# Reworked kernel opening: first pre-norm, transposes and first FFN chunk issued by a dedicated routine, with plan, loads and constants moved to match

A Trainium2 kernel in Tile, reviewed for correctness before it was run.

## The reference

~~~python
import math
import jax, jax.numpy as jnp
from jax import lax
import numpy as np
D_MODEL = 1024
BATCH = 1
SEQ = 256
DEPTH = 2
HEAD_DIM = 64
ROT_DIM = HEAD_DIM // 4
ROPE_THETA = 500000.0
DIFF_HEADS = 4
DIFF_VDIM = 2 * HEAD_DIM
SB_HEADS = 8
MOBA_HEADS = 8
MOBA_BLOCK = 256
MOBA_TOPK = 3
MOBA_Q_CHUNK = 64
Q_BLOCK = 128
FFN_DIM = 2816
NORM_EPS = 1e-6
DIFF_QK_W = DIFF_HEADS * 2 * HEAD_DIM
DIFF_W = DIFF_HEADS * DIFF_VDIM
SB_W = SB_HEADS * HEAD_DIM
MOBA_W = MOBA_HEADS * HEAD_DIM
IN_SIZES = (DIFF_QK_W, DIFF_QK_W, DIFF_W, SB_W, SB_W, SB_W, MOBA_W, MOBA_W, MOBA_W, D_MODEL, D_MODEL, D_MODEL)
IN_W = 3 * (DIFF_QK_W + DIFF_QK_W // 2) + 3 * SB_W + 3 * MOBA_W - 3 * (DIFF_QK_W // 2) + 3 * D_MODEL - 3 * DIFF_QK_W + DIFF_QK_W * 2 + DIFF_W
kernel_name = "hybrid_diff_stickbreak_moba_macaron"
def rms_norm(x, gain):
    xf = x.astype(jnp.float32)
    y = xf * lax.rsqrt(jnp.mean(xf * xf, axis=-1, keepdims=True) + NORM_EPS)
    return (y * gain.astype(jnp.float32)).astype(x.dtype)
def swiglu(x, wg, wu, wd):
    return (jax.nn.silu(x @ wg) * (x @ wu)) @ wd
def rope_tables(seq_len):
    pos = jnp.arange(seq_len, dtype=jnp.float32)
    inv_freq = ROPE_THETA ** (-jnp.arange(0, ROT_DIM, 2, dtype=jnp.float32) / ROT_DIM)
    ang = pos[:, None] * inv_freq[None, :]
    return jnp.cos(ang), jnp.sin(ang)
def partial_rope(x, cos, sin):
    half = ROT_DIM // 2
    c = cos.astype(x.dtype)
    s = sin.astype(x.dtype)
    x1 = x[..., :half]
    x2 = x[..., half:ROT_DIM]
    return jnp.concatenate([x1 * c - x2 * s, x2 * c + x1 * s, x[..., ROT_DIM:]], axis=-1)
def split_heads(t, n_heads):
    b, s, _ = t.shape
    return t.reshape(b, s, n_heads, -1).transpose(0, 2, 1, 3)
def merge_heads(t):
    b, h, s, d = t.shape
    return t.transpose(0, 2, 1, 3).reshape(b, s, h * d)
def sweep_blocks(fn, n_blocks):
    out = lax.map(fn, jnp.arange(n_blocks))
    n, b, h, blk, d = out.shape
    return out.transpose(1, 2, 0, 3, 4).reshape(b, h, n * blk, d)
def diff_attention(q, k, v, lam, cos, sin):
    seq = q.shape[3]
    q = partial_rope(q, cos, sin)
    k = partial_rope(k, cos, sin)
    scale = HEAD_DIM ** -0.5
    kpos = jnp.arange(seq)
    lam = lam.astype(jnp.float32)
    def block(i):
        q0 = i * Q_BLOCK
        qb = lax.dynamic_slice_in_dim(q, q0, Q_BLOCK, axis=3)
        logits = jnp.einsum('bhmqd,bhmkd->bhmqk', qb, k).astype(jnp.float32) * scale
        qpos = q0 + jnp.arange(Q_BLOCK)
        causal = kpos[None, :] <= qpos[:, None]
        p = jax.nn.softmax(jnp.where(causal, logits, -jnp.inf), axis=-1)
        w = p[:, :, 0] - lam * p[:, :, 1]
        return jnp.einsum('bhqk,bhkd->bhqd', w.astype(v.dtype), v)
    return sweep_blocks(block, seq // Q_BLOCK)
def stick_breaking_attention(q, k, v):
    seq = q.shape[2]
    scale = HEAD_DIM ** -0.5
    kpos = jnp.arange(seq)
    def block(i):
        q0 = i * Q_BLOCK
        qb = lax.dynamic_slice_in_dim(q, q0, Q_BLOCK, axis=2)
        z = jnp.einsum('bhqd,bhkd->bhqk', qb, k).astype(jnp.float32) * scale
        qpos = q0 + jnp.arange(Q_BLOCK)
        strict = kpos[None, :] < qpos[:, None]
        log_keep = jnp.where(strict, jax.nn.log_sigmoid(-z), 0.0)
        shifted = jnp.concatenate([log_keep[..., 1:], jnp.zeros_like(log_keep[..., :1])], axis=-1)
        log_surv = lax.cumsum(shifted, axis=3, reverse=True)
        w = jnp.where(strict, jnp.exp(jax.nn.log_sigmoid(z) + log_surv), 0.0)
        return jnp.einsum('bhqk,bhkd->bhqd', w.astype(v.dtype), v)
    return sweep_blocks(block, seq // Q_BLOCK)
def moba_attention(q, k, v, cos, sin):
    b, h, seq, hd = q.shape
    q = partial_rope(q, cos, sin)
    k = partial_rope(k, cos, sin)
    nb = -(-seq // MOBA_BLOCK)
    pad = nb * MOBA_BLOCK - seq
    kp = jnp.pad(k, ((0, 0), (0, 0), (0, pad), (0, 0)))
    vp = jnp.pad(v, ((0, 0), (0, 0), (0, pad), (0, 0)))
    kblk = kp.reshape(b, h, nb, MOBA_BLOCK, hd)
    vblk = vp.reshape(b, h, nb, MOBA_BLOCK, hd)
    kmean = jnp.mean(kblk, axis=3)
    topk = min(MOBA_TOPK, nb)
    scale = hd ** -0.5
    blk_ids = jnp.arange(nb)
    gather = jax.vmap(jax.vmap(lambda a, idx: a[idx]))
    def chunk(i):
        q0 = i * MOBA_Q_CHUNK
        qb = lax.dynamic_slice_in_dim(q, q0, MOBA_Q_CHUNK, axis=2)
        qpos = q0 + jnp.arange(MOBA_Q_CHUNK)
        own = q0 // MOBA_BLOCK
        gate = jnp.einsum('bhqd,bhnd->bhqn', qb, kmean).astype(jnp.float32)
        gate = jnp.where(blk_ids < own, gate, -jnp.inf)
        _, idx = lax.top_k(gate, topk)
        ksel = gather(kblk, idx)
        vsel = gather(vblk, idx)
        past_ok = jnp.arange(topk) < own
        lp = jnp.einsum('bhqd,bhqrkd->bhqrk', qb, ksel).astype(jnp.float32) * scale
        lp = jnp.where(past_ok[:, None], lp, -jnp.inf).reshape(b, h, MOBA_Q_CHUNK, topk * MOBA_BLOCK)
        kown = lax.dynamic_slice_in_dim(kp, own * MOBA_BLOCK, MOBA_BLOCK, axis=2)
        vown = lax.dynamic_slice_in_dim(vp, own * MOBA_BLOCK, MOBA_BLOCK, axis=2)
        lo = jnp.einsum('bhqd,bhkd->bhqk', qb, kown).astype(jnp.float32) * scale
        own_pos = own * MOBA_BLOCK + jnp.arange(MOBA_BLOCK)
        lo = jnp.where(own_pos[None, :] <= qpos[:, None], lo, -jnp.inf)
        p = jax.nn.softmax(jnp.concatenate([lp, lo], axis=-1), axis=-1)
        pp = p[..., :topk * MOBA_BLOCK].reshape(b, h, MOBA_Q_CHUNK, topk, MOBA_BLOCK).astype(v.dtype)
        po = p[..., topk * MOBA_BLOCK:].astype(v.dtype)
        return (jnp.einsum('bhqrk,bhqrkd->bhqd', pp, vsel)
                + jnp.einsum('bhqk,bhkd->bhqd', po, vown))
    return sweep_blocks(chunk, seq // MOBA_Q_CHUNK)
def hybrid_mixer(h, w_in, w_diff_o, w_sb_o, w_moba_o, w_out,
                 lq1, lk1, lq2, lk2, diff_g, lambda_init, cos, sin):
    b, s, _ = h.shape
    proj = h @ w_in
    offsets = np.cumsum(IN_SIZES)[:-1].tolist()
    (dq, dk, dv, sq, sk, sv, mq, mk, mv, g_diff, g_sb, g_moba) = jnp.split(proj, offsets, axis=-1)
    dq = dq.reshape(b, s, DIFF_HEADS, 2, HEAD_DIM).transpose(0, 2, 3, 1, 4)
    dk = dk.reshape(b, s, DIFF_HEADS, 2, HEAD_DIM).transpose(0, 2, 3, 1, 4)
    lam = (jnp.exp(jnp.sum(lq1.astype(jnp.float32) * lk1.astype(jnp.float32)))
           - jnp.exp(jnp.sum(lq2.astype(jnp.float32) * lk2.astype(jnp.float32))) + lambda_init)
    a_out = diff_attention(dq, dk, split_heads(dv, DIFF_HEADS), lam, cos, sin)
    a_out = merge_heads(rms_norm(a_out, diff_g) * (1.0 - lambda_init))
    b_out = merge_heads(stick_breaking_attention(split_heads(sq, SB_HEADS),
                                                 split_heads(sk, SB_HEADS),
                                                 split_heads(sv, SB_HEADS)))
    c_out = merge_heads(moba_attention(split_heads(mq, MOBA_HEADS),
                                       split_heads(mk, MOBA_HEADS),
                                       split_heads(mv, MOBA_HEADS), cos, sin))
    merged = (jax.nn.sigmoid(g_diff) * (a_out @ w_diff_o)
              + jax.nn.sigmoid(g_sb) * (b_out @ w_sb_o)
              + jax.nn.sigmoid(g_moba) * (c_out @ w_moba_o))
    return merged @ w_out
def setup_inputs(seed: int = 0) -> dict:
    key = jax.random.key(seed)
    ks = jax.random.split(key, 24)
    f32 = jnp.float32
    def nrm(k, shape, fan_in):
        return jax.random.normal(k, shape, f32) * (fan_in ** -0.5)
    def gain(k, shape):
        return 1.0 + 0.02 * jax.random.normal(k, shape, f32)
    L, D = DEPTH, D_MODEL
    return {
        "x": jax.random.normal(ks[0], (BATCH, SEQ, D), f32),
        "w_in": nrm(ks[1], (L, D, IN_W), D),
        "w_diff_o": nrm(ks[2], (L, DIFF_W, D), DIFF_W),
        "w_sb_o": nrm(ks[3], (L, SB_W, D), SB_W),
        "w_moba_o": nrm(ks[4], (L, MOBA_W, D), MOBA_W),
        "w_out": nrm(ks[5], (L, D, D), D),
        "lam_q1": 0.1 * jax.random.normal(ks[6], (L, HEAD_DIM), f32),
        "lam_k1": 0.1 * jax.random.normal(ks[7], (L, HEAD_DIM), f32),
        "lam_q2": 0.1 * jax.random.normal(ks[8], (L, HEAD_DIM), f32),
        "lam_k2": 0.1 * jax.random.normal(ks[9], (L, HEAD_DIM), f32),
        "diff_norm_g": gain(ks[10], (L, DIFF_VDIM)),
        "ffn1_wg": nrm(ks[11], (L, D, FFN_DIM), D),
        "ffn1_wu": nrm(ks[12], (L, D, FFN_DIM), D),
        "ffn1_wd": nrm(ks[13], (L, FFN_DIM, D), FFN_DIM),
        "ffn2_wg": nrm(ks[14], (L, D, FFN_DIM), D),
        "ffn2_wu": nrm(ks[15], (L, D, FFN_DIM), D),
        "ffn2_wd": nrm(ks[16], (L, FFN_DIM, D), FFN_DIM),
        "g_ffn1_pre": gain(ks[17], (L, D)),
        "g_ffn1_post": gain(ks[18], (L, D)),
        "g_mix_pre": gain(ks[19], (L, D)),
        "g_mix_post": gain(ks[20], (L, D)),
        "g_ffn2_pre": gain(ks[21], (L, D)),
        "g_ffn2_post": gain(ks[22], (L, D)),
    }
def reference(x, w_in, w_diff_o, w_sb_o, w_moba_o, w_out, lam_q1, lam_k1, lam_q2, lam_k2,
              diff_norm_g, ffn1_wg, ffn1_wu, ffn1_wd, ffn2_wg, ffn2_wu, ffn2_wd,
              g_ffn1_pre, g_ffn1_post, g_mix_pre, g_mix_post, g_ffn2_pre, g_ffn2_post):
    cos, sin = rope_tables(x.shape[1])
    for l in range(DEPTH):
        lambda_init = 0.8 - 0.6 * math.exp(-0.3 * l)
        x = x + 0.5 * rms_norm(swiglu(rms_norm(x, g_ffn1_pre[l]), ffn1_wg[l], ffn1_wu[l], ffn1_wd[l]),
                               g_ffn1_post[l])
        mixed = hybrid_mixer(rms_norm(x, g_mix_pre[l]), w_in[l], w_diff_o[l], w_sb_o[l], w_moba_o[l],
                             w_out[l], lam_q1[l], lam_k1[l], lam_q2[l], lam_k2[l], diff_norm_g[l],
                             lambda_init, cos, sin)
        x = x + rms_norm(mixed, g_mix_post[l])
        x = x + 0.5 * rms_norm(swiglu(rms_norm(x, g_ffn2_pre[l]), ffn2_wg[l], ffn2_wu[l], ffn2_wd[l]),
                               g_ffn2_post[l])
    return x
_drawn_inputs = setup_inputs
def setup_inputs(seed=0):
    import zlib
    import numpy as np
    out = dict(_drawn_inputs(seed))
    spreads = {}
    factors = {'lam_q2': 3.227,
     'diff_norm_g': 3.524,
     'g_ffn1_post': 3.798,
     'g_mix_post': 2.82,
     'g_ffn2_pre': 4.358,
     'g_ffn2_post': 18.982}
    for name, (base, spread) in spreads.items():
        noise = np.random.default_rng([zlib.crc32(name.encode()), seed]).standard_normal(out[name].shape)
        drawn = base * np.exp(spread * noise) if base else spread * noise
        out[name] = __import__('jax').numpy.asarray(drawn.astype(out[name].dtype))
    for name, factor in factors.items():
        out[name] = (out[name] * factor).astype(out[name].dtype)
    return out
~~~

## The kernel before

This version passed the check below.

Parts that the change does not touch are left out, as marked.

~~~python
import itertools
import math
from contextlib import ExitStack
import concourse.bass as bass
import concourse.tile as tile
from concourse import mybir
from concourse._compat import with_exitstack
F32 = mybir.dt.float32
F32R = mybir.dt.float32r
BF16 = mybir.dt.bfloat16
AF = mybir.ActivationFunctionType
ALU = mybir.AluOpType
AX = mybir.AxisListType
PSUM = bass.MemoryType.PSUM
P = 128
D = 1024
KD = D // P
SEQ = 256
NT = SEQ // P
L = 2
FF = 2816
FC = 256
NFC = FF // FC
HEADS = 8
HD = 64
ROT = 16
EPS = 1e-6
BIG = 1.0e30
BLK = 2048
FFN_BLKS = 3 * NFC
IN_CHUNKS = 15
MIX_BLKS = 2 * IN_CHUNKS + 6 + 4
LAYER_BLKS = 2 * FFN_BLKS + MIX_BLKS
HALF = BLK // 2
W_BUFS = 5
RAW_BUFS = 5
AHEAD = 3
WARM = 15
CONSTANTS = 24
START = 5
SOON = 200
DMA_SUMS = ()
REST_HEADS, REST_GATE, REST_FFN = 6, 3, 4
REST_STICK, REST_STICK_EXP, REST_DIFF, REST_MOBA, REST_MAPS, REST_NORM = 9, 4, 5, 7, 4, 7
HALVES = (slice(0, D // 2), slice(D // 2, D))
C_ID, C_MS, C_MZ, C_TRI, C_ONE, C_ROPE = 0, 128, 256, 384, 512, 640
C_W = C_ROPE + NT * 2 * ROT
class Stream:
    def __init__(self, nc, wall, raw, wp, uses):
        self.nc, self.wall, self.raw, self.wp = nc, wall, raw, wp
        self.uses, self.now = uses, 0
        self.last = {k: n for n, k in enumerate(uses)}
        self.items = list(dict.fromkeys(k for k in uses if k is not None))
        self.first = {}
        for n, k in enumerate(uses):
            self.first.setdefault(k, n)
        self.ready, self.raws, self.held = {}, {}, 0
        self.ops, self.blocks, self.thirds = [], [], {}
        for k in self.items:
            if not isinstance(k, int) and "T3" in DMA_SUMS:
                self.thirds[k[1][1]] = k[1][3]
            self.ops += [(k, op) for op in self.recipe(k)]
            for blk in self.loads(k):
                self.blocks.append(blk)
        self.done = self.loaded = 0
    def loads(self, k):
        if isinstance(k, int):
# ... lines 68 to 70 left out
    def recipe(self, k):
        if isinstance(k, int):
            n = 4 if self.first[k] == 0 else 2
            return [("split", k, c, (k,) if c == n - 1 else (), n) for c in range(n)]
        name, (b11, b12, b21, b22) = k
        at, plus, free = {"B11": (b11, None, ()), "T1": (b11, b12, ()), "B21": (b21, None, ()),
                          "T2": (b11, b22, ()), "B22": (b22, None, ()),
                          "T3": (b12, b22, (b12, b22)), "T4": (b11, b21, (b11, b21))}[name]
        ops = [("add", at, plus, c) for c in range(2)] if plus is not None and name not in DMA_SUMS else []
        ops += [("split", at, c, free if c else (), 2) for c in range(2)]
        after = {"B11": ("T1", b11, b12), "T1": ("T2", b11, b22), "T2": ("T4", b11, b21)}.get(name)
        if after and after[0] in DMA_SUMS:
            ops += [("dma", *after[1:])]
        return ops
    def load(self, most=RAW_BUFS):
        while self.loaded < len(self.blocks) and len(self.raws) < most:
            i = self.blocks[self.loaded]
            w = self.raws[i] = self.raw.tile([P, BLK], F32, tag="raw", name=f"raw{i}")
            step = BLK // 4 if self.loaded == 0 else BLK
            for c in range(0, BLK, step):
                self.nc.sync.dma_start(w[:, c:c + step], self.wall[i, :, c:c + step])
            self.loaded += 1
            if i in self.thirds:
                self.add_by_dma(i, self.thirds[i])
    def add_by_dma(self, at, plus):
        self.nc.gpsimd.dma_start(self.raws[at], self.wall[plus], accum_op=ALU.add)
    def room(self, k):
        return k in self.ready or len(self.live()) < W_BUFS - self.held
    def live(self):
        return [i for i in self.ready if self.last[i] >= self.now]
    def hold(self):
        assert len(self.live()) < W_BUFS, self.now
        return [self.wp.tile([P, BLK], F32R, tag="w" + c, name=f"held{c}{self.now}") for c in ("hi", "lo")]
    def step(self):
# ... lines 105 to 109 left out
        elif op[0] == "add":
            c = slice(op[3] * HALF, (op[3] + 1) * HALF)
            nc.vector.tensor_add(self.raws[op[1]][:, c], self.raws[op[1]][:, c], self.raws[op[2]][:, c])
        else:
            _, at, n, free, of = op
            if k not in self.ready:
                self.ready[k] = [self.wp.tile([P, BLK], F32R, tag="w" + c, name=f"w{c}{len(self.ready)}")
                                 for c in ("hi", "lo")]
            c = slice(n * BLK // of, (n + 1) * BLK // of)
            hi, lo = (a[:, c] for a in self.ready[k])
            w = self.raws[at][:, c]
            nc.scalar.activation(hi, w, AF.Copy)
            nc.vector.tensor_sub(lo, w, hi.bitcast(F32))
            for f in free:
                del self.raws[f]
        self.done += 1
        self.load()
    def ahead(self, most):
        while self.done < len(self.ops) and most > 0:
            k = self.ops[self.done][0]
            if self.first[k] > self.now + AHEAD or not self.room(k):
                return
            self.step()
            most -= 1
    def get(self, k):
        while k not in self.ready or (self.done < len(self.ops) and self.ops[self.done][0] == k):
            self.step()
        return self.ready[k]
@with_exitstack
def trunk(ctx: ExitStack, tc, x, wall, gpre, gpost, lamv, dgain, cst, out):
    nc = tc.nc
    cp = ctx.enter_context(tc.tile_pool(name="const", bufs=1))
    raw = ctx.enter_context(tc.tile_pool(name="raw", bufs=RAW_BUFS))
    wp = ctx.enter_context(tc.tile_pool(name="w", bufs=W_BUFS))
    sp = ctx.enter_context(tc.tile_pool(name="act", bufs=2))
    ps = ctx.enter_context(tc.tile_pool(name="ps", bufs=2, space=PSUM))
    tr_tags = itertools.cycle(("tr", "z"))
    z_taken = []
    def tr_tile(shape, name, tag=None):
        return ps.tile(shape, F32, tag=tag or ("tr" if z_taken else next(tr_tags)), name=name, bufs=1)
    warm = cp.tile([P, 1], F32, tag="warm", name="warm")
    nc.gpsimd.memset(warm, 0.0)
    nc.scalar.activation(warm, warm, AF.Silu)
    row = sp.tile([1, D], F32, tag="t4", name="row", bufs=4)
    ident = cp.tile([P, P], F32, tag="ident", name="ident")
    xs = [cp.tile([P, D], F32, tag=f"x{t}", name=f"x{t}") for t in range(NT)]
    nc.scalar.dma_start(row, gpre[:1, :])
    for h in (0, D // 2):
        nc.sync.dma_start(xs[0][:, h:h + D // 2], x[:P, h:h + D // 2])
    nc.sync.dma_start(ident, cst[:, C_ID:C_ID + P])
    zero = sp.tile([P, 512], BF16, tag="tok", name="zero", bufs=4)
    nc.vector.memset(zero, 0.0)
    ones = cp.tile([1, P], F32, tag="ones", name="ones")
    nc.gpsimd.memset(ones, 1.0)
    gains = {("pre", 0): ps.tile([P, D], F32, tag="acc", name="gpre0")}
    for c in HALVES:
        nc.tensor.matmul(gains["pre", 0][:, c], ones, row[:, c], start=True, stop=True)
    idle = ps.tile([P, 512], F32, tag="gu", name="idle")
    for _ in range(WARM):
        nc.tensor.matmul(idle, zero[:, :P], zero, start=True, stop=True)
    def gain(kind, i):
        if (kind, i) not in gains:
            src = gpre if kind == "pre" else gpost
            g = sp.tile([P, D], F32, tag="gain", name=f"g{kind}{i}", bufs=2)
            nc.sync.dma_start(g, bass.AP(tensor=src.tensor, offset=src.offset + i * D,
                                         ap=[[0, P], [1, D]]))
            gains[kind, i] = g
        return gains[kind, i]
    plan = program()
    w = Stream(nc, wall, raw, wp, [k for _, k in plan if k is not None])
    w.load(1)
    nc.sync.dma_start(xs[1], x[P:, :])
    w.load(3)
    dg = cp.tile([P, L], F32, tag="dg", name="dg")
    nhalf = cp.tile([P, 4], F32, tag="nhalf", name="nhalf")
    nc.gpsimd.memset(nhalf, -0.5)
    def rstd_of(ssq, k, name, tag="rstd", eps=EPS):
        r = sp.tile([P, k], F32, tag=tag, name=name, bufs=4)
        nc.vector.tensor_scalar(r, ssq[0], eps, *ssq[1:] or [None], op0=ALU.add,
                                **({"op1": ALU.add} if ssq[1:] else {}))
        nc.gpsimd.tensor_tensor(r, r, nhalf[:, :k], op=ALU.pow)
        return r
    def sumsq(src, junk, name, scale):
        s = sp.tile([P, 1], F32, tag="ssq", name=name + "s", bufs=4)
# ... lines 194 to 204 left out
    def start(task):
        next(task)
        side.append(task)
        return task
    def finish(task):
        for _ in task:
            pass
    def soon():
        return tc.high_priority(offset=SOON)
    def pair(nk, name, tag, bufs):
        if nk == 2:
            both = sp.tile([P, 2, nk, P], F32R, tag=tag, name=name, bufs=bufs)
            return [both[:, 0], both[:, 1]]
        if tag == "xT":
            return [sp.tile([P, nk, P], F32R, tag=tag + c, name=name + c, bufs=bufs) for c in "hl"]
        return [sp.tile([P, nk, P], F32R, tag=tag, name=name + c, bufs=bufs) for c in "hl"]
    def split_T(src, dst, a, n, name, keep=None):
        hi, lo = (d[:, a:a + n] for d in dst[:2])
        pt = tr_tile([P, 4, P], name, "tr" if name[0] == "f" and n == 2 else None)
        for k in range(n):
            nc.tensor.transpose(pt[:, k, :], src[:, (a + k) * P:(a + k + 1) * P], ident)
        with soon():
            nc.scalar.activation(hi, pt[:, :n], AF.Copy)
            nc.vector.tensor_sub(lo, pt[:, :n], hi.bitcast(F32))
        if keep is not None:
            later.append((keep[:, a:a + n], pt[:, :n]))
            if not starting:
                kept()
    later, starting = [], []
    def kept():
        with soon():
            while later:
                o, x = later.pop(0)
                nc.scalar.activation(o, x, AF.Copy)
    def split_T_later(src, dst, a, n, name, ticks):
        yield from rest(ticks)
        split_T(src, dst, a, n, name)
    xg, quads = {}, {}
    def normed(t, i, between=None):
        with soon():
            xg[t] = sp.tile([P, D], F32, tag="t4", name=f"xg{i}{t}", bufs=4)
            r = rstd_of([sumsq(xs[t][:, c], xg[t][:, c], f"n{i}{t}{n}", D ** -0.5) for n, c in enumerate(HALVES)],
                        1, f"n{i}{t}r", "rpre")
            for c in HALVES:
                if between:
                    between()
                nc.vector.scalar_tensor_tensor(xg[t][:, c], xs[t][:, c], r, gain("pre", i)[:, c],
                                               op0=ALU.mult, op1=ALU.mult)
    def prenorm(t, i, name):
        src = xg.pop(t)
        quads[t] = sp.tile([P, KD, P], F32, tag="t4", name=name + "q", bufs=4)
        xT = pair(KD, name + "T", "xT", NT)
        yield xT
        for a in (0, 4):
            split_T(src, xT, a, 4, f"{name}p{a}", quads[t])
            yield
    def postnorm(t, acc, i, scale, name, times=1.0):
        y = sp.tile([P, D], F32, tag="t4", name=name + "y", bufs=4)
        junk = sp.tile([P, D], F32, tag="t4", name=name + "j", bufs=4)
        g = gain("post", i)
        with soon():
            f = D ** -0.5 / scale
            r = rstd_of([sumsq(acc[:, c], junk[:, c], f"{name}{n}", f) for n, c in enumerate(HALVES)],
                        1, name + "r", eps=EPS * (times / scale) ** 2)
            for c in HALVES:
                nc.vector.tensor_mul(y[:, c], acc[:, c], g[:, c])
        for c in HALVES:
            with soon():
                nc.vector.scalar_tensor_tensor(xs[t][:, c], y[:, c], r, xs[t][:, c],
                                               op0=ALU.mult, op1=ALU.add)
                if i + 1 == 3 * L:
                    nc.scalar.dma_start(out[t * P:(t + 1) * P, c], xs[t][:, c])
        if i + 1 < 3 * L:
            normed(t, i + 1)
        yield
        yield
    def mm3(o, xT, k, wblk, kk, width, first, last, **kw):
        xh, xl = xT
        wh, wl = (b.rearrange("p (k n) -> p k n", n=width) for b in wblk)
        for n in range(0, width, 512):
            nc.tensor.matmul(o[:, n:n + 512], xh[:, k, :], wh[:, kk, n:n + 512],
                             start=first, stop=False, **kw)
            nc.tensor.matmul(o[:, n:n + 512], xh[:, k, :], wl[:, kk, n:n + 512],
                             start=False, stop=False, **kw)
        for n in range(0, width, 512):
            nc.tensor.matmul(o[:, n:n + 512], xl[:, k, :], wh[:, kk, n:n + 512],
                             start=False, stop=last, **kw)
    def block(o, left, k, first, last):
        wb = w.get(k)
        for kk in range(4):
            mm3(o, left, kk, wb, kk, 512, first and kk == 0, last and kk == 3,
                skip_group_check=True)
            if kk % 2:
                tick()
        yield
    def wide(acc, xT, k0, j, first, last):
        wb = w.get(j)
        if last:
            for c in HALVES:
                for kk in range(2):
                    wh, wl = (b.rearrange("p (k n) -> p k n", n=D)[:, kk, c] for b in wb)
                    for x, y in ((0, wh), (0, wl), (1, wh)):
                        nc.tensor.matmul(acc[:, c], xT[x][:, k0 + kk, :], y, start=False,
                                         stop=kk == 1 and x == 1)
                tick()
            return
        for kk in range(2):
            mm3(acc, xT, k0 + kk, wb, kk, D, first and kk == 0, last and kk == 1)
            tick()
    class Lanes:
        def __init__(self, i, j):
            self.i, self.j, self.nm = i, j, f"{'fm'[i % 3 == 1]}{i}"
            self.xT, self.S, self.acc, self.hs, self.o, self.c, self.begin, self.end = ({} for _ in range(8))
        def pre(self, t, a):
            if not a:
                self.begin[t] = prenorm(t, self.i, f"{self.nm}{t}")
                self.xT[t] = next(self.begin[t])
            next(self.begin[t])
        def sums(self, t=None, held=None):
            (a11, a12), (a21, a22) = ([quads[t][:, k:k + 4] for k in (0, 4)] for t in range(2))
            for n, o, x, op, y in (("1", a22, a21, ALU.subtract, a22), ("2", a22, a22, ALU.subtract, a11),
                                   ("3", a11, a11, ALU.subtract, a21), ("4", a12, a12, ALU.add, a22)):
                nc.vector.tensor_tensor(o, x, y, op=op)
                if held:
                    hi, lo = self.S[n] = [b.rearrange("p (n k q) -> p n k q", n=4, k=4)[:, int(n) - 1]
                                          for b in held]
                else:
                    hi, lo = self.S[n] = pair(4, f"{self.nm}S{n}", "k2", 8)
                nc.scalar.activation(hi, o, AF.Copy)
                nc.vector.tensor_sub(lo, o, hi.bitcast(F32))
            quads.clear()
        def left(self, n):
            if n in "14":
                t = 0 if n == "1" else 1
                return [b[:, 4 * t:4 * t + 4] for b in self.xT[t]]
            if n == "2":
                return [b[:, 4:] for b in self.xT[0]]
            return self.S[{"5": "1", "6": "2", "7": "3", "3": "4"}[n]]
        def part(self, t, hb):
            return [b[:, 4 * hb:4 * hb + 4] for b in self.xT[t]]
        def seven(self, n, c, k):
            bank = {"1": "X", "2": "X", "5": "Z", "3": "Z"}.get(n, "Y")
            o, q = self.o, self.c
            if n in "156":
                tag = "z" if bank == "Z" else "gu"
                o[bank] = ps.tile([P, 512], F32, tag=tag, name=f"{self.nm}c{c}{bank}",
                                  bufs=1 if bank == "Z" else 2)
# ... lines 352 to 384 left out
    class FFN(Lanes):
        def pre(self, t, a):
            super().pre(t, a)
            if t and a:
                self.sums()
        def tmp(self, c, cell):
            return sp.tile([P, 512], F32, tag="tok" if cell == "11" else "mg", name=f"{self.nm}c{c}h{cell}",
                           bufs=4)
        def complete(self, cell, c, gu, h):
            t, n = int(cell[0]) - 1, int(cell[1]) - 1
            self.act(t, c + n, gu, h)
        def act(self, t, c, gu, h):
            with soon():
                nc.scalar.activation(h[:, :FC], gu[:, :FC], AF.Silu)
# ... lines 399 to 402 left out
        def up(self, t, c, hb, k):
            if hb == 0:
                self.o[t] = ps.tile([P, 512], F32, tag="gu", name=f"{self.nm}{t}gu{c}")
            for _ in block(self.o[t], self.part(t, hb), k, hb == 0, hb == 1):
                pass
            if hb:
                h = sp.tile([P, 512], F32, tag="tok", name=f"{self.nm}{t}h{c}", bufs=4)
                self.act(t, c, self.o[t], h)
        def down(self, t, c, k):
            if c == 0:
                self.acc[t] = ps.tile([P, D], F32, tag="acc", name=f"{self.nm}{t}acc")
# ... lines 414 to 419 left out
    rope_t = cp.tile([P, NT * 2 * ROT], F32, tag="rope", name="rope_t")
    rope = rope_t.rearrange("p (t k r) -> p t k r", t=NT, k=2)
    mask_s = cp.tile([P, P], F32, tag="masks", name="mask_s")
    mask_z = cp.tile([P, P], F32, tag="maskz", name="mask_z")
    tri = cp.tile([P, 2, P], F32R, tag="tri", name="tri")
    lam = cp.tile([P, L], F32, tag="lam", name="lam")
    lsum = cp.tile([P, L, 2], F32, tag="lsum", name="lsum")
    def constants():
        cs = sp.tile([P, C_W], F32, tag="t4", name="cs", bufs=4)
        lv = sp.tile([P, L, 4, HD], F32, tag="tok", name="lv", bufs=4)
# ... lines 430 to 436 left out
        lprod = sp.tile([P, L, 2, HD], F32, tag="tok", name="lprod", bufs=4)
# ... lines 438 to 446 left out
    def rotate(src, t, name):
# ... lines 448 to 451 left out
        a = sp.tile([P, HEADS, ROT], F32, tag="rot", name=name + "ra", bufs=4)
        b = sp.tile([P, HEADS, ROT], F32, tag="rot", name=name + "rb", bufs=4)
# ... lines 454 to 457 left out
    def heads_T(dst, tok, t, scale, rot, name):
# ... lines 459 to 461 left out
        r = dst[name] = sp.tile([P, 4, P], F32, tag="k2", name=name, bufs=8)
# ... lines 463 to 471 left out
    def softmax(t, mixer, qT, ms, name):
        nk, n = (t + 1) * P, len(ms) // 2
        s = ps.tile([P, 2, n, nk], F32, tag="acc", name=name + "S")
# ... lines 475 to 481 left out
        mn = sp.tile([P, 2, n], F32, tag="mn", name=name + "m")
        nc.vector.tensor_reduce(mn, s, axis=AX.X, op=ALU.min)
        e = sp.tile([P, 2, n, nk], F32, tag="t4", name=name + "e", bufs=4)
        sm = sp.tile([P, 2, n], F32, tag="sm", name=name + "s")
# ... lines 486 to 489 left out
        r = sp.tile([P, 2, n], F32, tag="rs", name=name + "r")
        nc.vector.reciprocal(r, sm)
        return e, r
    def maps_T(e, cols, t, name):
# ... lines 494 to 497 left out
        r = sp.tile([P, 4, P], F32, tag="tok", name=name, bufs=4)
        nc.scalar.activation(r[:, :len(blocks)], pt[:, :len(blocks)], AF.Copy)
        return {b: r[:, n, :] for n, b in enumerate(blocks)}
    def diff_attention(y, t, l, qT, name):
        yield
        po = sp.tile([P, 4, P], F32, tag="tok", name=name + "o", bufs=4)
        for g, ms in enumerate(groups(t)):
# ... lines 505 to 507 left out
            lr = sp.tile([P, n], F32, tag="lr", name=f"{name}lr{g}")
# ... lines 509 to 525 left out
        sq = sp.tile([P, 4, P], F32, tag="tok", name=name + "sq", bufs=4)
        nc.scalar.activation(sq, po, AF.Square, scale=P ** -0.5)
        ssq = sp.tile([P, 4], F32, tag="ssq4", name=name + "ssq")
# ... lines 529 to 563 left out
    def stick_attention(y, t, qT, name):
        yield
        for g, ms in enumerate(groups(t)):
# ... lines 567 to 569 left out
            z = ps.tile([P, 2, t + 1, n, P], F32, tag="acc", name=nm + "z")
# ... lines 571 to 576 left out
            a = sp.tile([P, 2, t + 1, n, P], F32, tag="t4", name=nm + "a", bufs=4)
# ... lines 578 to 584 left out
            sh = sp.tile([P, 2, t + 1, n, P], F32R, tag="t4", name=nm + "sh", bufs=4)
            sl = sp.tile([P, 2, t + 1, n, P], F32R, tag="t4", name=nm + "sl", bufs=4)
# ... lines 587 to 596 left out
            wt = sp.tile([P, 2, t + 1, n, P], F32, tag="t4", name=nm + "w", bufs=4)
# ... lines 598 to 607 left out
    class Mixer(Lanes):
# ... lines 609 to 612 left out
        def take(self):
            w.held = 1
        def sums(self):
            super().sums(held=w.hold())
        def tmp(self, c, cell):
            t = int(cell[0])
            if (c, t) not in self.tiles:
                self.tiles[c, t] = sp.tile([P, 2, 512], F32, tag="gain", name=f"{self.nm}{c}C{t}", bufs=2)
            return self.tiles[c, t][:, int(cell[1]) - 1]
        def complete(self, cell, c, o, h):
            t, n = int(cell[0]) - 1, int(cell[1]) - 1
            if c == "g":
                nc.scalar.activation(h, o, AF.Tanh, scale=0.5)
                self.s["c", t, n] = h
                return
            if o is not h:
                nc.scalar.activation(h, o, AF.Copy)
            self.heads(t, c, n, h)
        def heads(self, t, mx, part, tok):
            name = f"{self.nm}{t}{mx}{'qk'[part]}"
            scale = 1.0 if part else 0.125 if mx == "b" else -0.125
            self.chains.setdefault((t, mx), []).append(start(heads_T(self.qk, tok, t, scale, mx != "b", name)))
            self.begun(t, mx)
        def begun(self, t, mx):
            if len(self.chains[t, mx]) < 3:
                return
            name = f"{self.nm}{t}{mx}"
            self.ys[t, mx] = pair(4, name + "y", "mT", 8)
            self.att[t, mx] = start(self.attend(t, mx, name))
        def attend(self, t, mx, name):
# ... lines 643 to 650 left out
            elif mx == "b":
                yield from stick_attention(y, t, q, name)
            else:
                yield from moba_attention(y, t, q, name)
        def qkv(self, t, mx, part, hb, k):
            if not hb:
                self.o[t] = ps.tile([P, 512], F32, tag="gu", name=f"{self.nm}{t}{mx}{part}")
            o = self.o[t]
            for _ in block(o, self.part(t, hb), k, hb == 0, hb == 1):
                pass
            if not hb:
                return
            n = f"{self.nm}{t}{mx}"
            if part < 2:
                tok = sp.tile([P, 512], F32, tag="tok", name=f"{n}{part}tok", bufs=4)
                nc.scalar.activation(tok, o, AF.Copy)
                self.heads(t, mx, part, tok)
            else:
                v = vS[mx, t] = sp.tile([P, 512], F32, tag="k2", name=n + "v", bufs=8)
                nc.scalar.activation(v, o, AF.Copy)
                self.chains.setdefault((t, mx), []).append(iter(()))
                self.begun(t, mx)
        def gate(self, t, mx, n, hb, k):
            if not hb:
                self.o[t] = ps.tile([P, 512], F32, tag="gu", name=f"{self.nm}{t}{mx}g{n}")
            o = self.o[t]
            for _ in block(o, self.part(t, hb), k, hb == 0, hb == 1):
                pass
            if hb:
                s = self.s[mx, t, n] = sp.tile([P, 512], F32, tag="mg" if mx == "a" else "tok",
                                               name=f"{self.nm}{t}{mx}s{n}", bufs=4)
                nc.scalar.activation(s, o, AF.Tanh, scale=0.5)
        def wo(self, t, mx, n, k):
            finish(self.att[t, mx])
            o = ps.tile([P, 512], F32, tag="gu", name=f"{self.nm}{t}{mx}y{n}")
            for _ in block(o, self.ys[t, mx], k, True, True):
                pass
            s = self.s.pop((mx, t, n))
            if mx == "a":
                self.m[t, n] = s
                nc.vector.scalar_tensor_tensor(s, s, 1.0, o, op0=ALU.add, op1=ALU.mult)
                return
            m = self.m[t, n]
            nc.vector.scalar_tensor_tensor(s, s, 1.0, o, op0=ALU.add, op1=ALU.mult)
            nc.vector.tensor_add(m, m, s)
            if mx == "c":
                w.held = 0
                nm = f"{self.nm}{t}"
                d = self.mT[t, n] = pair(4, f"{nm}gT{n}", "mT", 8)
                d.append(start(split_T_later(m, d, 0, 4, f"{nm}gp{n}", REST_GATE)))
        def out(self, t, q, k):
            if not q:
                self.acc[t] = ps.tile([P, D], F32, tag="acc", name=f"{self.nm}{t}acc")
            d = self.mT[t, q // 2]
            if q % 2 == 0:
                finish(d.pop())
            wide(self.acc[t], d, q % 2 * 2, k, q == 0, q == 3)
        def post(self, t):
            if t not in self.end:
                self.end[t] = postnorm(t, self.acc[t], self.i, 1.0, f"{self.nm}{t}o", times=2.0)
            next(self.end[t])
    now = {}
    gains_of = {}
    def run(step, k):
        kind, n, t, *a = step
        l, sub = divmod(n, 3)
        if k is not None:
            waiting[:] = side
            w.ahead(4)
        else:
            waiting[:] = []
        if n not in now:
            j = l * LAYER_BLKS + (0, FFN_BLKS, FFN_BLKS + MIX_BLKS)[sub]
            now[n] = (Mixer if sub == 1 else FFN)(n, j)
        getattr(now[n], kind)(*([] if t is None else [t]), *a, *((k,) if k is not None else ()))
        if k is not None:
            w.now += 1
    with tc.manual_schedule(engines={nc.scalar.engine, nc.vector.engine}):
        starting.append(1)
        normed(0, 0, w.step)
        for n, (step, k) in enumerate(plan[:START]):
            run(step, k)
            if n < 2:
                w.step()
            if n == 1:
                normed(1, 0, w.step)
                kept()
                starting.clear()
    for n, (step, k) in enumerate(plan[START:]):
        if n == CONSTANTS:
            constants()
        run(step, k)
def program():
    out = []
    for n in range(3 * L):
        l, sub = divmod(n, 3)
        j = l * LAYER_BLKS + (0, FFN_BLKS, FFN_BLKS + MIX_BLKS)[sub]
        steps = mixer_steps(n, j) if sub == 1 else ffn_steps(n, j)
        if n:
            i = max(i for i, (_, k) in enumerate(out) if k is not None)
            out.insert(i + 1, steps.pop(1))
            out.insert(i, steps.pop(0))
        out += steps
    return out
# ... lines 755 to 757 left out
def mixer_steps(n, j):
    base = {"a": 0, "b": 6, "c": 18}
    gates = {"a": 12, "b": 24, "c": 30}
    def p(c, name):
        ju = [j + 30, j + 33] if c == "g" else [j + base[c], j + base[c] + 2]
        return (("seven", n, name, c), sevens(ju, 0, 1)[name])
    def x(t, mx, i):
        return (("qkv", n, t, mx, i // 2, i % 2), j + base[mx] + i)
    def g(t, mx, i, hb):
        return (("gate", n, t, mx, i, hb), j + gates[mx] + 3 * i + hb)
    def o(t, mx, i):
        return (("wo", n, t, mx, i), j + gates[mx] + 3 * i + 2)
    def f(t, q):
        return (("out", n, t, q), j + 36 + q)
    def none(kind, t, *a):
        return ((kind, n, t, *a), None)
    pre = [[none("pre", t, a) for a in range(2)] for t in range(2)]
    post = [none("post", t) for t in range(2)]
    out = pre[0] + [x(0, "a", 0), x(0, "a", 1), x(0, "a", 2), pre[1][0], x(0, "a", 3), pre[1][1], x(1, "a", 0),
                    x(1, "a", 1), none("take", None), x(0, "a", 4), x(1, "a", 2), x(0, "a", 5), x(1, "a", 3),
                    none("sums", None), p("b", "1"), x(1, "a", 4), x(1, "a", 5)]
    for mx, last in ("b", "a"), ("c", "b"):
        v = [x(t, mx, 4 + i) for t in range(2) for i in range(2)]
        G = [[[g(t, last, i, hb) for hb in range(2)] for t in range(2)] for i in range(2)]
        if mx == "b":
            out.append(p(mx, "5"))
        out += v[:2] + [p(mx, "2"), p(mx, "3"), *v[2:], p(mx, "6"), *G[0][0], p(mx, "7"), *G[0][1], p(mx, "4")]
        out += [o(0, last, 0), *G[1][0], o(1, last, 0), *G[1][1]]
# ... lines 786 to 791 left out
def ffn_steps(n, j):
    ju = {c: j + (0 if c == 0 else 3 * c - 1) for c in range(NFC)}
    jd = {c: j + (3 * c + 4 if c < NFC - 1 else FFN_BLKS - 1) for c in range(NFC)}
    def u(t, c, hb):
        return (("up", n, t, c, hb), ju[c] + hb)
    def d(t, c):
        return (("down", n, t, c), jd[c])
    def p(c, name):
        return (("seven", n, name, c), sevens(ju, c, c + 1)[name])
    def none(kind, t, *a):
        return ((kind, n, t, *a), None)
    def seven(c, e, rest, last=()):
# ... lines 804 to 808 left out
        return out + [p(c, "7")] + more() + [*last[:1], p(c, "4"), *last[1:]]
    def two(c):
        return [d(t, e) for e in (c, c + 1) for t in range(2)]
    pre = [[none("pre", t, a) for a in range(2)] for t in range(2)]
    post = [none("post", t) for t in range(2)]
    if n:
        out = pre[0] + [u(0, 0, 0), u(0, 0, 1), p(1, "1"), pre[1][0], p(1, "2"), pre[1][1],
                        u(1, 0, 0), u(1, 0, 1), d(0, 0), p(1, "5"), u(0, 3, 0), u(0, 3, 1), p(1, "6"), p(1, "3"),
                        d(1, 0), u(1, 3, 0), u(1, 3, 1), p(1, "7"), d(0, 3), p(1, "4"), d(1, 3)]
        out += seven(4, 6, two(1), (d(0, 6), d(1, 6))) + seven(7, 9, two(4))
        out += [d(0, 7), u(0, 10, 0), u(0, 10, 1), u(1, 10, 0), u(1, 10, 1), d(0, 9), d(0, 8), d(0, 10)]
        return out + [post[0], d(1, 7), post[0], d(1, 9), d(1, 8), d(1, 10), post[1], post[1]]
    out = pre[0] + [u(0, 0, 0), *pre[1], u(1, 0, 0), u(0, 0, 1), u(1, 0, 1), u(0, 3, 0), u(1, 3, 0),
                    d(0, 0), d(1, 0), u(0, 3, 1), u(1, 3, 1)]
    out += seven(1, 6, [d(0, 3), d(1, 3)], (d(0, 6), d(1, 6))) + seven(4, 9, two(1)) + seven(7, 10, two(4))
    out += [d(0, 9), d(0, 7), d(0, 8), d(0, 10)]
    return out + [post[0], d(1, 9), post[0], d(1, 7), d(1, 8), d(1, 10), post[1], post[1]]
def _blocks(a):
    import numpy as np
    def f(n):
        return np.asarray(a[n])
    layers = []
    for l in range(L):
        def ffn(n):
            wg = f(n + "_wg")[l].reshape(KD, P, NFC, FC)
            wu = f(n + "_wu")[l].reshape(KD, P, NFC, FC)
            gu = np.stack([wg, wu], axis=3)
            gu = gu.transpose(2, 0, 1, 3, 4).reshape(NFC, 2, 4, P, 512)
            gu = gu.transpose(0, 1, 3, 2, 4).reshape(NFC, 2, P, BLK)
            wd = f(n + "_wd")[l].reshape(NFC, 2, P, D).transpose(0, 2, 1, 3).reshape(NFC, P, BLK)
            order = []
            for c in range(NFC):
                order += [gu[c, 0], gu[c, 1]]
                if c:
                    order.append(wd[c - 1])
            return order + [wd[NFC - 1]]
        win = f("w_in")[l].reshape(2, 4, P, IN_CHUNKS, 512).transpose(3, 0, 2, 1, 4)
        win = win.reshape(IN_CHUNKS, 2, P, BLK)
        def chunks(c):
            return [win[c + i, h] for i in range(3) for h in range(2)]
        def gated(i, n):
            wo = f(n)[l].reshape(4, P, 2, 512).transpose(2, 1, 0, 3).reshape(2, P, BLK)
            return [b for h in range(2) for b in (win[9 + 2 * i + h, 0], win[9 + 2 * i + h, 1], wo[h])]
        mix = chunks(0) + chunks(3) + gated(0, "w_diff_o") + chunks(6)
        mix += gated(1, "w_sb_o") + gated(2, "w_moba_o")
        wout = f("w_out")[l].reshape(4, 2, P, D).transpose(0, 2, 1, 3).reshape(4, P, BLK)
        mix += list(wout)
        layers += ffn("ffn1") + mix + ffn("ffn2")
    return np.stack(layers)
def _constants():
# ... lines 859 to 870 left out
    table = np.stack([np.concatenate([cos, cos], 1), np.concatenate([-sin, sin], 1)], axis=1)
    c[:, C_ROPE:] = table.reshape(NT, P, 2 * ROT).transpose(1, 0, 2).reshape(P, -1)
    return c
def kernel(**inputs):
    import numpy as np
    import concourse.bacc as bacc
    from concourse.bass_utils import run_bass_kernel_spmd
    a = {k: np.asarray(v) for k, v in inputs.items()}
    arrays = {
        "x": a["x"].reshape(SEQ, D),
        "wall": _blocks(a),
        "gpre": np.stack([a["g_ffn1_pre"], a["g_mix_pre"], a["g_ffn2_pre"]], 1).reshape(3 * L, D),
        "gpost": np.stack([a["g_ffn1_post"], a["g_mix_post"], a["g_ffn2_post"]], 1).reshape(3 * L, D),
        "lamv": np.stack([a["lam_q1"], a["lam_k1"], a["lam_q2"], a["lam_k2"]], 1),
        "dgain": a["diff_norm_g"].T,
        "cst": _constants(),
    }
    arrays = {k + "_dram": np.ascontiguousarray(v) for k, v in arrays.items()}
    nc = bacc.Bacc("TRN2", target_bir_lowering=False, num_devices=1,
                   dynamic_dma_scratch_size=1024)
    args = [nc.dram_tensor(k, v.shape, F32, kind="ExternalInput").ap() for k, v in arrays.items()]
    o = nc.dram_tensor("out_dram", (SEQ, D), F32, kind="ExternalOutput").ap()
    with tile.TileContext(nc) as tc:
        trunk(tc, *args, o)
    r = run_bass_kernel_spmd(nc, [arrays], core_ids=[0])
    return r.results[0]["out_dram"].reshape(1, SEQ, D)
~~~

## The change

The change shortens the time before dense matmul work begins. The first norm's gain is applied after the transpose, as a per-partition factor loaded as a [128, 8] table, so the row broadcast through PSUM is no longer needed. The first gate/up product of token tile 0 runs as plain fp32 matmuls on the raw weight blocks, without waiting for the hi/lo split. The plan drops the steps this replaces, computes the Strassen sums as their own step, and loads the constants earlier.

~~~diff
--- before.py
+++ after.py
@@ -34,11 +34,10 @@
 HALF = BLK // 2
 W_BUFS = 5
 RAW_BUFS = 5
 AHEAD = 3
-WARM = 15
-CONSTANTS = 24
-START = 5
+WARM = 12
+CONSTANTS = 18
 SOON = 200
 DMA_SUMS = ()
 REST_HEADS, REST_GATE, REST_FFN = 6, 3, 4
 REST_STICK, REST_STICK_EXP, REST_DIFF, REST_MOBA, REST_MAPS, REST_NORM = 9, 4, 5, 7, 4, 7
@@ -85,9 +84,9 @@
     def load(self, most=RAW_BUFS):
         while self.loaded < len(self.blocks) and len(self.raws) < most:
             i = self.blocks[self.loaded]
             w = self.raws[i] = self.raw.tile([P, BLK], F32, tag="raw", name=f"raw{i}")
-            step = BLK // 4 if self.loaded == 0 else BLK
+            step = BLK // (4, 2, 1)[min(self.loaded, 2)]
             for c in range(0, BLK, step):
                 self.nc.sync.dma_start(w[:, c:c + step], self.wall[i, :, c:c + step])
             self.loaded += 1
             if i in self.thirds:
@@ -135,9 +134,9 @@
         while k not in self.ready or (self.done < len(self.ops) and self.ops[self.done][0] == k):
             self.step()
         return self.ready[k]
 @with_exitstack
-def trunk(ctx: ExitStack, tc, x, wall, gpre, gpost, lamv, dgain, cst, out):
+def trunk(ctx: ExitStack, tc, x, wall, gpre, gfirst, gpost, lamv, dgain, cst, out):
     nc = tc.nc
     cp = ctx.enter_context(tc.tile_pool(name="const", bufs=1))
     raw = ctx.enter_context(tc.tile_pool(name="raw", bufs=RAW_BUFS))
     wp = ctx.enter_context(tc.tile_pool(name="w", bufs=W_BUFS))
@@ -148,26 +147,22 @@
     def tr_tile(shape, name, tag=None):
         return ps.tile(shape, F32, tag=tag or ("tr" if z_taken else next(tr_tags)), name=name, bufs=1)
     warm = cp.tile([P, 1], F32, tag="warm", name="warm")
     nc.gpsimd.memset(warm, 0.0)
+    ident = cp.tile([P, P], F32, tag="ident", name="ident")
+    first_gain = cp.tile([P, KD], F32, tag="first", name="first_gain")
+    xs = [cp.tile([P, D], F32, tag=f"x{t}", name=f"x{t}") for t in range(NT)]
+    for q, h in ((nc.sync, 0), (nc.scalar, D // 2)):
+        q.dma_start(xs[0][:, h:h + D // 2], x[:P, h:h + D // 2])
     nc.scalar.activation(warm, warm, AF.Silu)
-    row = sp.tile([1, D], F32, tag="t4", name="row", bufs=4)
-    ident = cp.tile([P, P], F32, tag="ident", name="ident")
-    xs = [cp.tile([P, D], F32, tag=f"x{t}", name=f"x{t}") for t in range(NT)]
-    nc.scalar.dma_start(row, gpre[:1, :])
-    for h in (0, D // 2):
-        nc.sync.dma_start(xs[0][:, h:h + D // 2], x[:P, h:h + D // 2])
     nc.sync.dma_start(ident, cst[:, C_ID:C_ID + P])
+    nc.sync.dma_start(first_gain, gfirst)
     zero = sp.tile([P, 512], BF16, tag="tok", name="zero", bufs=4)
     nc.vector.memset(zero, 0.0)
-    ones = cp.tile([1, P], F32, tag="ones", name="ones")
-    nc.gpsimd.memset(ones, 1.0)
-    gains = {("pre", 0): ps.tile([P, D], F32, tag="acc", name="gpre0")}
-    for c in HALVES:
-        nc.tensor.matmul(gains["pre", 0][:, c], ones, row[:, c], start=True, stop=True)
     idle = ps.tile([P, 512], F32, tag="gu", name="idle")
     for _ in range(WARM):
         nc.tensor.matmul(idle, zero[:, :P], zero, start=True, stop=True)
+    gains = {}
     def gain(kind, i):
         if (kind, i) not in gains:
             src = gpre if kind == "pre" else gpost
             g = sp.tile([P, D], F32, tag="gain", name=f"g{kind}{i}", bufs=2)
@@ -226,29 +221,20 @@
         with soon():
             nc.scalar.activation(hi, pt[:, :n], AF.Copy)
             nc.vector.tensor_sub(lo, pt[:, :n], hi.bitcast(F32))
         if keep is not None:
-            later.append((keep[:, a:a + n], pt[:, :n]))
-            if not starting:
-                kept()
-    later, starting = [], []
-    def kept():
-        with soon():
-            while later:
-                o, x = later.pop(0)
-                nc.scalar.activation(o, x, AF.Copy)
+            with soon():
+                nc.scalar.activation(keep[:, a:a + n], pt[:, :n], AF.Copy)
     def split_T_later(src, dst, a, n, name, ticks):
         yield from rest(ticks)
         split_T(src, dst, a, n, name)
     xg, quads = {}, {}
-    def normed(t, i, between=None):
+    def normed(t, i):
         with soon():
             xg[t] = sp.tile([P, D], F32, tag="t4", name=f"xg{i}{t}", bufs=4)
             r = rstd_of([sumsq(xs[t][:, c], xg[t][:, c], f"n{i}{t}{n}", D ** -0.5) for n, c in enumerate(HALVES)],
                         1, f"n{i}{t}r", "rpre")
             for c in HALVES:
-                if between:
-                    between()
                 nc.vector.scalar_tensor_tensor(xg[t][:, c], xs[t][:, c], r, gain("pre", i)[:, c],
                                                op0=ALU.mult, op1=ALU.mult)
     def prenorm(t, i, name):
         src = xg.pop(t)
@@ -724,20 +710,57 @@
             now[n] = (Mixer if sub == 1 else FFN)(n, j)
         getattr(now[n], kind)(*([] if t is None else [t]), *a, *((k,) if k is not None else ()))
         if k is not None:
             w.now += 1
-    with tc.manual_schedule(engines={nc.scalar.engine, nc.vector.engine}):
-        starting.append(1)
-        normed(0, 0, w.step)
-        for n, (step, k) in enumerate(plan[:START]):
-            run(step, k)
-            if n < 2:
+    def begin():
+        f = now[0] = FFN(0, 0)
+        raws = [w.raws[k] for k in range(2)]
+        def factor(t):
+            xg[t] = sp.tile([P, D], F32, tag="t4", name=f"xg0{t}", bufs=4)
+            return rstd_of([sumsq(xs[t][:, c], xg[t][:, c], f"n0{t}{n}", D ** -0.5) for n, c in enumerate(HALVES)],
+                           1, f"n0{t}r", "rpre")
+        def rows(t, r):
+            for c in HALVES:
+                nc.vector.tensor_scalar(xg[t][:, c], xs[t][:, c], r, None, op0=ALU.mult)
+            f.xT[t] = pair(KD, f"{f.nm}{t}T", "xT", NT)
+            quads[t] = sp.tile([P, KD, P], F32, tag="t4", name=f"{f.nm}{t}q", bufs=4)
+        def turn(t, a):
+            pt = tr_tile([P, 4, P], f"{f.nm}{t}p{a}")
+            for k in range(4):
+                nc.tensor.transpose(pt[:, k, :], xg[t][:, (a + k) * P:(a + k + 1) * P], ident)
+            nc.vector.tensor_mul(quads[t][:, a:a + 4], pt, first_gain[:, a:a + 4, None].to_broadcast([P, 4, P]))
+        def split(t, a):
+            hi, lo = (d[:, a:a + 4] for d in f.xT[t])
+            nc.scalar.activation(hi, quads[t][:, a:a + 4], AF.Copy)
+            nc.vector.tensor_sub(lo, quads[t][:, a:a + 4], hi.bitcast(F32))
+        def whole(o, hb):
+            for kk in range(4):
+                nc.tensor.matmul(o, quads[0][:, 4 * hb + kk], raws[hb][:, kk * 512:(kk + 1) * 512],
+                                 start=hb == kk == 0, stop=hb == 1 and kk == 3)
+        with tc.manual_schedule(engines={nc.scalar.engine, nc.vector.engine, nc.tensor.engine}):
+            rows(0, factor(0))
+            turn(0, 0)
+            turn(0, 4)
+            o = ps.tile([P, 512], F32, tag="gu", name=f"{f.nm}0gu0")
+            whole(o, 0)
+            for _ in range(2):
                 w.step()
-            if n == 1:
-                normed(1, 0, w.step)
-                kept()
-                starting.clear()
-    for n, (step, k) in enumerate(plan[START:]):
+            r = factor(1)
+            w.step()
+            rows(1, r)
+            for a in (0, 4):
+                turn(1, a)
+            split(1, 0)
+            w.step()
+            whole(o, 1)
+            w.step()
+            split(1, 4)
+            w.step()
+            for a in (0, 4):
+                split(0, a)
+        f.act(0, 0, o, sp.tile([P, 512], F32, tag="tok", name=f"{f.nm}0h0", bufs=4))
+    begin()
+    for n, (step, k) in enumerate(plan):
         if n == CONSTANTS:
             constants()
         run(step, k)
 def program():
@@ -817,10 +840,9 @@
                         d(1, 0), u(1, 3, 0), u(1, 3, 1), p(1, "7"), d(0, 3), p(1, "4"), d(1, 3)]
         out += seven(4, 6, two(1), (d(0, 6), d(1, 6))) + seven(7, 9, two(4))
         out += [d(0, 7), u(0, 10, 0), u(0, 10, 1), u(1, 10, 0), u(1, 10, 1), d(0, 9), d(0, 8), d(0, 10)]
         return out + [post[0], d(1, 7), post[0], d(1, 9), d(1, 8), d(1, 10), post[1], post[1]]
-    out = pre[0] + [u(0, 0, 0), *pre[1], u(1, 0, 0), u(0, 0, 1), u(1, 0, 1), u(0, 3, 0), u(1, 3, 0),
-                    d(0, 0), d(1, 0), u(0, 3, 1), u(1, 3, 1)]
+    out = [u(1, 0, 0), u(1, 0, 1), u(0, 3, 0), u(1, 3, 0), d(0, 0), none("sums", None), d(1, 0), u(0, 3, 1), u(1, 3, 1)]
     out += seven(1, 6, [d(0, 3), d(1, 3)], (d(0, 6), d(1, 6))) + seven(4, 9, two(1)) + seven(7, 10, two(4))
     out += [d(0, 9), d(0, 7), d(0, 8), d(0, 10)]
     return out + [post[0], d(1, 9), post[0], d(1, 7), d(1, 8), d(1, 10), post[1], post[1]]
 def _blocks(a):
@@ -879,8 +901,9 @@
     arrays = {
         "x": a["x"].reshape(SEQ, D),
         "wall": _blocks(a),
         "gpre": np.stack([a["g_ffn1_pre"], a["g_mix_pre"], a["g_ffn2_pre"]], 1).reshape(3 * L, D),
+        "gfirst": a["g_ffn1_pre"][0].reshape(KD, P).T,
         "gpost": np.stack([a["g_ffn1_post"], a["g_mix_post"], a["g_ffn2_post"]], 1).reshape(3 * L, D),
         "lamv": np.stack([a["lam_q1"], a["lam_k1"], a["lam_q2"], a["lam_k2"]], 1),
         "dgain": a["diff_norm_g"].T,
         "cst": _constants(),
~~~

## The check

The check is the build for the chip, then a run in the instruction-level simulator with its race detector on. The run must end, and the outputs must be finite and agree with the reference within bounds. The ways it can end:

A. it passes
B. a data race: two accesses to the same memory (SBUF, PSUM or DRAM) that nothing orders, a PSUM bank conflict among them
C. a semaphore race: a wait that different increments can meet, or an increment or clear that is not ordered with a wait and can change what the wait sees
D. deadlock or hang: instructions wait on each other for ever, whether the build finds the cycle, the simulator stops, or the run times out
E. NaN or inf turns up in an output or on the way
F. wrong values: finite, but they differ from the reference by more than the check allows
G. a read of memory that was never written or still holds another tile's data, or an access out of bounds
H. the build refuses the kernel: no space, an operand or instruction that the hardware rules do not allow, or a check of the builder such as low-precision accumulation
I. the chip stops the program with an error

## The review, before the run

**Raw weight blocks: highest risk.**
- `whole` now reads `raws[hb]` directly, and the stream later recycles those slots.
- `w.load(1)` and `w.load(3)` load blocks 0, 1 and 8, because the plan's uses begin 0, 1, 8, 8, 4, 4, 9, 9. Keys 0 and 1 therefore exist when `begin` takes them.
- `begin` makes six `w.step()` calls. Block 0 has four split ops, since `first[0] == 0`, and block 1 has two.
- Step 4 deletes raw 0, and `whole(o, 0)` comes before step 1. Step 6 deletes raw 1, and `whole(o, 1)` comes before step 5.
- Every reader thus precedes the `load()` that reuses the slot, and the tile release waits for the PE reads.
- Items keep their order 0, 1, 8, 4, 9. From block 8 on, the positions in `first` and `last` move by two.

**PSUM.**
- Acc uses 4 banks, gu 2, tr 1 and z 1, which is 8 in all.
- The four `turn` tiles take tr, z, tr, z. Each reuse follows the earlier `tensor_mul` in code order.
- `idle` and `o` take the two gu slots. `u(1,0,0)` reuses the slot of `idle`. `u(0,3,0)` reuses the slot of `o`, after `f.act` has been issued.
- The group in `o` opens only at `hb == kk == 0` and closes at hb 1, kk 3. The transposes between its halves go to other banks, so no zero region is shared.
- `tensor_mul` has only one PSUM input.

**Manual order.**
- PE runs transposes for tile 0, `whole(o, 0)`, transposes for tile 1, then `whole(o, 1)`.
- The ACT and DVE orders come from the same program. Each wait points to an earlier instruction, so no cycle exists across the three engines.

**SBUF slots.**
- t4 holds xg0, quads0, xg1 and quads1, exactly four, because `row` is gone. The next t4 tile is `cs`, long after xg0 is free.
- `ssq` uses four of 4 slots and `rpre` two of 4. The two `xT` pairs fill two slots per tag, and writing tile 1 first does no harm.
- Removing the one-row `ones` tile more than pays for the 32-byte `first_gain`.

**Constants at step 18.**
- They now fall inside `seven(1, 6, ...)` instead of at the start of `seven(4, ...)`. `lv` and `lprod` need two of four tok slots.
- The h3 transposes have had their four ticks by then. Cell 11 should be complete once products 1 and 2 are in.
- That leaves at most the h6 tiles live, so two slots are free. A brief third holder would only delay `lprod`, since its transposes do not depend on it.

**Layout.**
- `gfirst` is `reshape(KD, P).T`, so element [p, k] is gain k·128+p. That matches partition p of transposed chunk k.
- Columns kk·512 of block hb hold contraction chunk 4·hb+kk, which is paired with `quads[0][:, 4 * hb + kk]`. The result is [token, gate|up], as `act` expects.
- The dict order of `arrays` matches the new `trunk` signature.

**Plan bookkeeping.**
- `now[0]` is set before `run`, with j = 0, and both `xT` entries are filled in `begin`.
- `sums` is called with no argument and resolves to `Lanes.sums`. It runs at index 5, before `p(1, "1")` at about index 9.
- Its in-place writes to `quads` follow the reads in `whole` and `split`, and Tile tracks that dependence.
- `u(0,0,*)` is gone, and `f.act(0, 0, ...)` starts the same delayed transpose that `d(0,0)` consumes.
- The stale entries in `xg` are overwritten by `normed` before `prenorm` pops them.

**Numerics.**
- (x·r)·gain is the same product as before, with the transpose between the two multiplications. The first chunk becomes plain fp32 instead of a three-term split.
- hi and lo are still produced as F32R by ACT and DVE.

**Builder.**
- fp32 matmuls with 512 columns were already accepted for the gain broadcast.
- The least trusted place is `first_gain[:, a:a + 4, None].to_broadcast([P, 4, P])` feeding a PSUM multiply, together with adding the tensor engine to `manual_schedule`. Both look legal.

A 84%, B 2%, C 1%, D 5%, E 1%, F 2%, G 2%, H 3%, I 0%.

Forecast: A.

## The result

The version passed the check. It also gave the right result on a Trainium2 chip.

## Which parts matter

Each of these was run through the same check:

- the change without its part at lines 38 to 40 (from `WARM = 15`) of the kernel before: passed the check

## Why

The check passed and the chip run gave the right result. The only other run shown restores `WARM = 15`, `CONSTANTS = 24` and `START = 5`, and it passed too. With it in, neither three fewer warm-up matmuls nor the earlier constants decides the outcome. The rest below is read from the code; no run isolates those parts.

**Raw blocks read before the split.** `whole` reads `raws[hb]`, captured by `raws = [w.raws[k] for k in range(2)]`. The new plan uses keys 0, 1, 8, 8, 4, 4, 9, 9, so `w.load(1)` and `w.load(3)` have created blocks 0, 1 and 8 by then.

Block 0 has four split ops and block 1 has two. The fourth `w.step()` drops raw 0 and the sixth drops raw 1, and only then can `load()` ask for their slots. `whole(o, 0)` stands before the first step and `whole(o, 1)` between the fourth and fifth. Both readers are therefore recorded before the tile that wants the slot, and its DMA waits for them. Placing `whole(o, 1)` after the sixth step would put the reader behind that request (not run).

**One accumulation in two halves.** The group in `o` begins only at `hb == kk == 0`. The transposes of tile 1 in between go to `tr` and `z`, not to that bank. Writing `start=kk == 0` would have cleared the written-bits at the second half. By the Trainium skill's PSUM page that matmul overwrites instead of adding, so on a chip chunks 0 to 3 would be lost as finite wrong values (not run).

**Fixed order on three engines.** `manual_schedule` now also fixes the tensor engine. Inside `begin`, each transpose, multiply, split and matmul depends on something earlier in the code. The four `turn` tiles alternate between two single-slot tags, and each reuse comes after the earlier `tensor_mul`. No wait points forward, so no cycle forms among these engines.

**The gain after the transpose.** `reshape(KD, P).T` gives element [p, k] = gain k·128+p. That matches chunk k of a transposed tile, where features lie on partitions. Both `quads` and the hi/lo pair carry the gain, so the direct product and the Strassen sums use the same left operand. `reshape(P, KD)` would also have shape [128, 8] and would scale the wrong features (not run).

**Plan bookkeeping.** `now[0]` exists before `run`, so it is not built again. `FFN.pre` calls `sums` on its last step, and the first FFN no longer runs `pre`. `none("sums", None)` replaces that call; without it nothing shown would fill `S`, and `left("5")` would find no entry (not run). `f.act(0, 0, ...)` replaces the end of `up` for the dropped steps. The `gu` slot of `o` goes to `u(0, 3, 0)`, issued after that call.

**Constants.** Step numbers now count from the start of the plan. The old 24 was counted after five skipped entries, so it was entry 29, and the new plan is five entries shorter up to there. A value of 24 therefore keeps the old place, and 18 is six steps earlier. Both passed.

The evidence does not settle how close any slot or tolerance margin is, nor whether the change saves time. Parts of `step`, `act`, `seven` and `constants` are left out.

## On a chip

The chip run gave the right result, so correctness is not open for the run shown; whether the opening is faster is shown by nothing here. The Trainium skill's PSUM page says the written-bits persist between kernels, and here the opening's group does not depend on them because it begins with `start=hb == kk == 0`.

## The review in hindsight

The forecast was right. The step that answered the stated highest risk was counting the six `w.step()` calls against four split ops for block 0 and two for block 1, and placing both `whole` calls before the steps that free the raw tiles.

The step "Each wait points to an earlier instruction" closed the deadlock question for the tensor engine. The closing paragraph's doubt about adding the tensor engine to `manual_schedule` stands under Builder, so it asks whether the build accepts it, and the review says only "Both look legal". The broadcast multiply was a fair remaining doubt, since no shown line uses the same form.

The count "exactly four, because `row` is gone" is right but was not needed for the pass. The earlier version had five `t4` tiles in its opening, `row` included, and passed, so a fifth tile was no fault in itself.

The claim about ticks and live tok tiles at step 18 rests partly on lines left out. The run with the constants at 24 shows that this place was not decisive.

## What to carry to other kernels

When a routine reads a buffer that a streaming helper also frees, count the helper's steps and place every reader before the step that releases the slot. When an accumulation is split by other work, check that only its first matmul starts the group: by the skill's PSUM page a second start discards the earlier sum without an error. When steps are removed from a plan, list the side effects they carried and recompute every step number counted along it.
